# Two-layer adaptively modulated transformer trunk with mixed attention and convolutional MLP

A Trainium2 kernel in Tile, and a series of changes to it. Each change is traced through the code, then its result is given.

The kernel runs two layers over 1280 tokens (1024 sequence, 256 context); the residual stream is kept in the DRAM tile `x_s` and moves through SBUF tiles of [128, 8, n]. Products with `w_ada` give the shift, scale and gate vectors in `mods`; `norms` loads and normalizes token tiles, and `inproj` projects them and stores queries, keys and values in DRAM scratch for `attend`. `prep` and `mlp` then apply the output projection and the gated MLP to groups of columns. `wunit` splits fp32 weights into a high and a low part, and `mm3` adds three products per pair in PSUM, whose eight banks are divided among `psA`, `psS`, `psT` and `psD`. The framework derives every semaphore from tile accesses, and tiles of one tag take their slots in code order at their first write.

## The inputs

The reference program's inputs, by name, type and shape:

~~~text
x: float32 [1, 1024, 1024]
c: float32 [1, 1024]
ctx: float32 [1, 256, 1024]
c_ctx: float32 [1024]
w_ada: float32 [2, 1024, 6144]
b_ada: float32 [2, 6144]
norm1_g: float32 [2, 1024]
norm2_g: float32 [2, 1024]
w_in: float32 [2, 1024, 2048]
a_ws: float32 [2, 4, 128, 128]
a_bs: float32 [2, 4, 128]
b_qnorm: float32 [2, 64]
b_knorm: float32 [2, 64]
b_sink: float32 [2, 8]
c_qnorm: float32 [2, 32]
c_knorm: float32 [2, 32]
c_lam: float32 [2, 4, 32]
c_subln: float32 [2, 64]
w_out: float32 [2, 1024, 1024]
w_up: float32 [2, 1024, 5632]
conv_w: float32 [2, 3, 1, 5632]
conv_b: float32 [2, 5632]
w_down: float32 [2, 2816, 1024]
~~~

## The kernel

This version passes the check below. Parts that the changes do not touch are left out, as marked.

~~~python
import math
from contextlib import ExitStack
import numpy as np
import concourse.bass as bass
import concourse.tile as tile
from concourse import mybir
from concourse._compat import with_exitstack
F32 = mybir.dt.float32
F32R = mybir.dt.float32r
BF16 = mybir.dt.bfloat16
AF = mybir.ActivationFunctionType
ALU = mybir.AluOpType
AX = mybir.AxisListType
PSUM = bass.MemoryType.PSUM
DRAM = bass.MemoryType.DRAM
HK = (16, 13, 20, 12)
WD = ("dppp", "pdpd", "dppp", "dddd")
NE = ("pd", "d", "pd", "pd", "p")
AD = "mmmmd"
AN = "am"
NF = (4, 4, 4, 4, 3, 3)
NH = (14, 20)
P = 128
D = 1024
KT = D // P
SEQ = 1024
LC = 256
NT = SEQ + LC
NLT = SEQ // P
DEPTH = 2
DFF = 2816
NFF = DFF // P
EPS = 1e-6
NEG = -1.0e30
CK, BK, CQ, BQ = 0, 256, 384, 640
NQK = 1152
KEYS = {"ck": (CK, 256, 32), "bk": (BK, 128, 64), "cq": (CQ, 256, 32), "bq": (BQ, 512, 64)}
TERMS = ((0, 0), (0, 1), (1, 0))
@with_exitstack
def trunk(ctx: ExitStack, tc: tile.TileContext, a: dict):
    nc = tc.nc
    act, dve, pool, pe, sp = nc.scalar, nc.vector, nc.gpsimd, nc.tensor, nc.sync
    def mkpool(name, bufs, side="left", space=None):
        kw = {"space": space} if space is not None else {}
        return tc.alloc_tile_pool(name=name, bufs=bufs, side=side, reuse_waits="tile", **kw)
    const = ctx.enter_context(tc.tile_pool(name="const", bufs=1))
    dram = ctx.enter_context(tc.tile_pool(name="dram", bufs=1, space=DRAM))
    wr = ctx.enter_context(tc.tile_pool(name="wr", bufs=3))
    ws = ctx.enter_context(tc.tile_pool(name="ws", bufs=3))
    sm = ctx.enter_context(tc.tile_pool(name="sm", bufs=4))
    cst = const.tile([P, 2 * P + 8], F32, name="cst")
# ... lines 52 to 55 left out
    cbf = const.tile([P, 3 * P], BF16, name="cbf")
    ident_bf, mask_l, mask_u = cbf[:, 0:P], cbf[:, P:2 * P], cbf[:, 2 * P:3 * P]
    NR = 42
    cols = const.tile([P, NR], F32, name="cols")
    bcol = const.tile([P, DEPTH, 48], F32, name="bcol")
    mods = const.tile([P, DEPTH, 48, 2], F32, name="mods")
    amod = const.tile([P, DEPTH, 2, KT, 2], F32, name="amod")
    cw = const.tile([P, DEPTH, 4, 2 * NFF], F32, name="cw")
    bsh = const.tile([P, DEPTH, 4], F32, name="bsh")
    sg = const.tile([P, DEPTH], F32, name="sg")
    nsink = const.tile([P, DEPTH, 8], F32, name="nsink")
    nlam = const.tile([P, DEPTH], F32, name="nlam")
    cpad = const.tile([P, KT, 32], F32, name="cpad")
    four = const.tile([P, 32], F32, name="four")
    st = {"wd": 0}
    wb = {"zs": 4, "sq": 3, "kn": 3, "st": 2}
    xh = const.tile([P, KT], F32, name="xh")
    hal = const.tile([P, 2, KT, 2], F32R, name="hal")
    x_s = dram.tile([P, KT, NT], F32, name="x_s")
    qk_s = {(L, cb): dram.tile([2, n, NT], F32, name=f"qk_s{cb}{L}") for L in range(DEPTH)
            for cb, n in ((3, 256), (2, 384), (1, 512))}
    vb_s = [dram.tile([P, NT // P, P], F32, name=f"vb_s{L}") for L in range(DEPTH)]
    vc_s = [dram.tile([P, 4, NT // P, 64], F32, name=f"vc_s{L}") for L in range(DEPTH)]
    o_s = [dram.tile([2, D, NT], F32, name=f"o_s{L}") for L in range(DEPTH)]
    tab_s = {(L, k): dram.tile([NT, 2, KEYS[k][2]], F32, name=f"tab_{k}{L}") for L in range(DEPTH) for k in KEYS}
    E_ = {'p': pool, 'd': dve}
    def bcast_row(ap1, n):
        return ap1.rearrange("(o n) -> o n", o=1).to_broadcast([P, n])
    def sub(eng, lo, src, hi):
        eng.tensor_tensor(out=lo, in0=src, in1=hi.bitcast(F32), op=ALU.subtract)
    def wunit(src, nk, ncol, ws=ws, eng=pool):
        raw = wr.tile([P, nk, ncol], F32, tag="raw", name="raw")
        sp.dma_start(out=raw, in_=src.rearrange("(k p) c -> p k c", p=P))
        hl = ws.tile([P, 2, nk, ncol], F32R, tag="ws", name="wsp")
        act.activation(out=hl[:, 0], in_=raw, func=AF.Copy)
        if eng is pool and nk * ncol > 512:
            for k in range(nk):
                sub(eng, hl[:, 1, k], raw[:, k], hl[:, 0, k])
        else:
            sub(eng, hl[:, 1], raw, hl[:, 0])
        return hl
    def mm3(ps, w, h, nk, stat_w=True, first=True, last=True):
        for k in range(nk):
            for q, (i, j) in enumerate(TERMS):
                s = first and k == 0 and q == 0
                e = last and k == nk - 1 and q == 2
                if stat_w:
                    pe.matmul(ps, w(i, k), h(j, k), start=s, stop=e)
                else:
                    pe.matmul(ps, h(i, k), w(j, k), start=s, stop=e)
    def mod_chunk(L, ch, mkps, mkpt, ev, mkraw):
        ps = mkps()
        for c in range(2):
            for kth in range(2):
                raw = mkraw()
                c0 = ch * 512 + c * 256
                sp.dma_start(out=raw, in_=a["w_ada"][L, kth * 512:kth * 512 + 512, c0:c0 + 256]
                             .rearrange("(k p) c -> p k c", p=P))
                for j in range(4):
                    pe.matmul(ps[32 * j:32 * j + 32, c * 256:c * 256 + 256], cpad[:, 4 * kth + j, :], raw[:, j, :],
                              start=(kth == 0), stop=(kth == 1))
        dve.tensor_copy(ev, ps)
        pt = mkpt()
        for c in range(4):
            pe.transpose(pt[:, c * P:c * P + P], ev[:, c * P:c * P + P], ident)
        md = mods[:, L, ch * 4:ch * 4 + 4, :]
        dve.tensor_reduce(out=md, in_=pt.rearrange("p (c j s) -> p c s j", j=4, s=32)[:, :, 0:2, :], axis=AX.X,
                          op=ALU.add)
        dve.tensor_tensor(out=md, in0=md, in1=bcol[:, L, ch * 4:ch * 4 + 4].unsqueeze(2).to_broadcast([P, 4, 2]),
                          op=ALU.add)
    def mod_wide(L, ch, ns, mkraw, mkacc, mktr):
        acc = [mkacc() for _ in range(ns)]
        for j in range(4):
            raw = mkraw()
            sp.dma_start(out=raw, in_=a["w_ada"][L, j * 256:j * 256 + 256, ch * 512:ch * 512 + 512]
                         .rearrange("(k p) c -> p k c", p=P))
            for k in range(2):
                for s in range(ns):
                    c1 = cpad[:, 2 * j + k, s:s + 1]
                    if j == 0 and k == 0:
                        dve.tensor_scalar(out=acc[s], in0=raw[:, k], scalar1=c1, scalar2=None, op0=ALU.mult)
                    else:
                        dve.scalar_tensor_tensor(out=acc[s], in0=raw[:, k], scalar=c1, in1=acc[s],
                                                        op0=ALU.mult, op1=ALU.add)
        for s in range(ns):
            tr = mktr()
            dve.transpose(tr, acc[s])
            dve.tensor_reduce(out=st["modr"][:, :, ch, :, s].rearrange("p b m -> p m b"),
                              in_=tr.rearrange("p (m b j) -> p m b j", b=4, j=32), axis=AX.X, op=ALU.add)
    def mod_sum(L, c0, c1, ns, mkps):
        ps = mkps()
        n = (c1 - c0) * 4 * ns
# ... lines 148 to 150 left out
        dve.tensor_tensor(out=mods[:, L, 4 * c0:4 * c1, 0:ns], in0=ps[:, 0:n].rearrange("p (c s) -> p c s", s=ns),
                          in1=bcol[:, L, 4 * c0:4 * c1].unsqueeze(2).to_broadcast([P, 4 * (c1 - c0), ns]), op=ALU.add)
    def mod_scale(L, which):
        g = cols[:, 16 * L + 8 * which:16 * L + 8 * which + 8]
        c0 = 8 + 24 * which
        for s in range(2 - L * which):
            dve.scalar_tensor_tensor(out=amod[:, L, which, :, s], in0=mods[:, L, c0:c0 + 8, s], scalar=1.0,
                                     in1=g, op0=ALU.add, op1=ALU.mult)
    def norm_tile(L, which, src, s, hi, lo, mkps, mkbig, f=None, ss=None, eng=pool, add='a'):
        ms = sm.tile([P, 2], F32, tag="nms", name="nms")
        if ss is None:
            sq = mkbig()
            act.activation(out=sq, in_=src, func=AF.Square)
            red = sm.tile([P, P], F32, tag="red", name="red", bufs=1)
            dve.tensor_reduce(out=red, in_=sq.rearrange("p k t -> p t k"), axis=AX.X, op=ALU.add)
            ps = mkps()
            pe.transpose(ps[:, 0:P], red, ident)
            ss = ms[:, 0:1]
            dve.tensor_reduce(out=ss, in_=ps[:, 0:P], axis=AX.X, op=ALU.add)
        dve.tensor_scalar(out=ms[:, 1:2], in0=ss, scalar1=1.0 / D, scalar2=EPS, op0=ALU.mult, op1=ALU.add)
        rs = sm.tile([P, 1], F32, tag="nrs", name="nrs")
        pool.tensor_tensor(out=rs, in0=ms[:, 1:2], in1=mhalf[:, 0:1], op=ALU.pow)
        dg = sm.tile([P, P], F32, tag="dg", name="dg", bufs=2)
        dve.tensor_scalar(out=dg, in0=ident, scalar1=rs, scalar2=None, op0=ALU.mult)
        bc = mkps()
        pe.matmul(bc[:, 0:P], ones, dg, start=True, stop=True)
        f = mkbig() if f is None else f
        dve.tensor_tensor(out=f, in0=src, in1=bc[:, 0:P].unsqueeze(1).to_broadcast([P, KT, P]), op=ALU.mult)
        for k in range(KT):
            sc, sh = amod[:, L, which, k, s:s + 1], mods[:, L, 24 * which + k, s:s + 1]
            if add == 'd' or (add == 'm' and k % 2):
                dve.tensor_scalar(out=f[:, k], in0=f[:, k], scalar1=sc, scalar2=sh, op0=ALU.mult, op1=ALU.add)
            else:
                act.activation(out=f[:, k], in_=f[:, k], func=AF.Identity, scale=sc, bias=sh)
        act.activation(out=hi, in_=f, func=AF.Copy)
        sub(eng, lo, f, hi)
    def setup_c(ini, ips):
        cc = ini.tile([16, P], F32, name="cc")
        sp.dma_start(out=cc[0:8], in_=a["c"][0].rearrange("(k p) -> k p", p=P))
        sp.dma_start(out=cc[8:16], in_=a["c_ctx"].rearrange("(k p) -> k p", p=P))
        pr = ips()
        pe.transpose(pr[:, :16], cc, ident[:16, :16])
        th = ini.tile([P, 2, 16], F32, name="th")
        dve.tensor_copy(th[:, 0], pr[:, :16])
        act.activation(out=th[:, 1], in_=th[:, 0], func=AF.Tanh, scale=0.5)
        dve.scalar_tensor_tensor(out=th[:, 1], in0=th[:, 1], scalar=1.0, in1=th[:, 0], op0=ALU.add, op1=ALU.mult)
        dve.memset(cpad, 0.0)
        dve.tensor_reduce(out=four, in_=ident.rearrange("p (a i) -> p i a", i=32), axis=AX.X, op=ALU.add)
        for s in range(2):
            dve.tensor_scalar(out=cpad[:, :, s], in0=th[:, 1, 8 * s:8 * s + 8], scalar1=0.5, scalar2=None,
                              op0=ALU.mult)
        brow = ini.tile([96, P], F32, name="brow")
        sp.dma_start(out=brow, in_=a["b_ada"].rearrange("l (m p) -> (l m) p", p=P))
        pb = ips()
        pe.transpose(pb[:, :96], brow, ident[:96, :96])
        dve.tensor_copy(bcol, pb[:, :96].rearrange("p (l m) -> p l m", l=2))
    def setup(ini, ips):
        rows = ini.tile([NR, P], F32, name="rows")
        for L in range(DEPTH):
            sp.dma_start(out=rows[16 * L:16 * L + 8], in_=a["norm1_g"][L].rearrange("(k p) -> k p", p=P))
            sp.dma_start(out=rows[16 * L + 8:16 * L + 16], in_=a["norm2_g"][L].rearrange("(k p) -> k p", p=P))
            sp.dma_start(out=rows[32 + 4 * L:36 + 4 * L], in_=a["a_bs"][L])
            for h in range(2):
                sp.dma_start(out=rows[40 + L:41 + L, 64 * h:64 * h + 64], in_=a["c_subln"][L:L + 1, :])
        pr = ips()
        pe.transpose(pr[:, :NR], rows, ident[:NR, :NR])
        dve.tensor_copy(cols, pr[:, :NR])
    def load_wst(L, p, tag, mkp):
        wsr = p.tile([P, 512], F32, tag=tag, name="wsr", bufs=wb["zs"])
# ... lines 220 to 223 left out
        wst = st["wst"] = p.tile([P, 4, P], F32, tag="wst", name="wst", bufs=1)
        dve.tensor_copy(wst, pw.rearrange("p (g q) -> p g q", g=4))
    def setup2(ini, L, mkp):
        if L == 0:
            mk = ini.tile([P, 3 * P], F32, name="mk")
            sp.dma_start(out=mk, in_=a["k_mask"])
            dve.tensor_copy(cbf, mk)
            dve.tensor_scalar(out=bsh, in0=cols[:, 32:40].rearrange("p (l g) -> p l g", l=2), scalar1=0.5,
                              scalar2=None, op0=ALU.mult)
        for nm, d in (("c", 32), ("b", 64)):
            base = ini.tile([P, 2, NT // P, d], F32, tag=f"base{nm}", name="tbase")
            sp.dma_start(out=base, in_=a[f"k_rope_{nm}"].rearrange("(i p) c d -> p c i d", p=P))
            for w in "kq":
                gt = ini.tile([P, 2, d], F32, tag="gt", name="gt", bufs=2)
                sp.dma_start(out=gt[:, 0], in_=bcast_row(a[f"{nm}_{w}norm"][L], d))
                if w == "q":
                    dve.tensor_scalar(out=gt[:, 0], in0=gt[:, 0], scalar1=float(d) ** -0.5, scalar2=None,
                                      op0=ALU.mult)
                gg = gt.rearrange("p c (a b f) -> p c a b f", a=2, b=2)
                for b in range(2):
                    dve.tensor_copy(gg[:, 1, :, b, :], gg[:, 0, :, 1 - b, :])
                tb = ini.tile([P, 2, NT // P, d], F32, tag="tb", name="tb")
                for c in range(2):
                    E_["dp"[L]].tensor_tensor(out=tb[:, c], in0=base[:, c],
                                       in1=gt[:, c].unsqueeze(1).to_broadcast([P, NT // P, d]), op=ALU.mult)
                for c in range(2):
                    sp.dma_start(out=tab_s[L, nm + w][:, c].rearrange("(i p) d -> p i d", p=P), in_=tb[:, c])
        li = 0.8 - 0.6 * math.exp(-0.3 * L)
        dve.tensor_scalar(out=sg[:, L:L + 1], in0=cols[:, 40 + L:41 + L], scalar1=1.0 - li, scalar2=None,
                          op0=ALU.mult)
        snk = ini.tile([P, 8], F32, tag="snk", name="snk")
        sp.dma_start(out=snk, in_=bcast_row(a["b_sink"][L], 8))
        dve.tensor_scalar(out=nsink[:, L, :], in0=snk, scalar1=-1.0, scalar2=None, op0=ALU.mult)
        lp = ini.tile([P, 4, 32], F32, tag="lp", name="lp")
        sp.dma_start(out=lp, in_=bcast_row(a["c_lam"][L].rearrange("m d -> (m d)"), 128)
                     .rearrange("p (m d) -> p m d", m=4))
        pd = ini.tile([P, 2, 32], F32, tag="pd", name="pd")
        dve.tensor_tensor(out=pd, in0=lp[:, 0:4:2, :], in1=lp[:, 1:4:2, :], op=ALU.mult)
        sd = ini.tile([P, 2], F32, tag="sd", name="sd")
        dve.tensor_reduce(out=sd, in_=pd, axis=AX.X, op=ALU.add)
        act.activation(out=sd, in_=sd, func=AF.Exp)
        dve.scalar_tensor_tensor(out=nlam[:, L:L + 1], in0=sd[:, 1:2], scalar=-li, in1=sd[:, 0:1],
                                 op0=ALU.add, op1=ALU.subtract)
        cr = ini.tile([2 * NFF, 4, P], F32, tag="cr", name="cr")
        for j in range(3):
            sp.dma_start(out=cr[:, j, :], in_=a["conv_w"][L, j, 0].rearrange("(f p) -> f p", p=P))
        sp.dma_start(out=cr[:, 3, :], in_=a["conv_b"][L].rearrange("(f p) -> f p", p=P))
        pc = mkp()
        for j in range(4):
            pe.transpose(pc[:, j * 44:j * 44 + 44], cr[:, j, :], ident[:44, :44])
        dve.tensor_copy(cw[:, L], pc[:, :176].rearrange("p (j f) -> p j f", j=4))
        dve.tensor_scalar(out=cw[:, L, :, NFF:], in0=cw[:, L, :, NFF:], scalar1=0.5, scalar2=None, op0=ALU.mult)
    def load_x(i, wk, mkps):
        src = a["x"][0, i * P:i * P + P, :] if i < NLT else a["ctx"][0, (i - NLT) * P:(i - NLT) * P + P, :]
        xin = wk.tile([P, D], F32, tag="xin", name="xin")
        sp.dma_start(out=xin, in_=src)
        xc = wk.tile([P, KT, P], F32, tag="xc", name="xc", bufs=3)
        sq = wk.tile([P, D], F32, tag="nb", name="nb")
        ss = sm.tile([P, 1], F32, tag="xss", name="xss")
        act.activation(out=sq, in_=xin, func=AF.Square, accum_out=ss)
        for g in range(2):
            px = mkps()
            for k in range(4):
                kk = 4 * g + k
                pe.transpose(px[:, k * P:k * P + P], xin[:, kk * P:kk * P + P], ident)
            if g:
                dve.tensor_copy(xc[:, 4:8], px.rearrange("p (k t) -> p k t", k=4))
            else:
                act.activation(out=xc[:, 0:4], in_=px.rearrange("p (k t) -> p k t", k=4), func=AF.Copy)
        sp.dma_start(out=x_s[:, :, i * P:i * P + P], in_=xc)
        return xc, ss
    def reload_x(i, wk):
        xc = wk.tile([P, KT, P], F32, tag="xc", name="xc", bufs=1)
        sp.dma_start(out=xc, in_=x_s[:, :, i * P:i * P + P])
        return xc
    def rms_rope(L, zap, key, ti, wk, kn):
        _, n, d = KEYS[key]
        ns = n // d
        tb = wk.tile([P, 2, 64], F32, tag="tab", name="tab", bufs=2)
        sp.dma_start(out=tb[:, :, :d], in_=tab_s[L, key][ti * P:ti * P + P])
        sq = wk.tile([P, 512], F32, tag="sq", name="sq", bufs=wb["sq"])
        act.activation(out=sq[:, :n], in_=zap, func=AF.Square)
        ss = sm.tile([P, 2, 8], F32, tag="ss", name="ss")
# ... lines 307 to 309 left out
        rs = sm.tile([P, 8], F32, tag="rs", name="rs")
# ... lines 311 to 313 left out
        r2 = wk.tile([P, 512], F32, tag="sq", name="r2", bufs=wb["sq"])
# ... lines 315 to 324 left out
    def to_scratch(src, nct, wk, mkps, store):
# ... lines 326 to 328 left out
        st = wk.tile([P, 2 * 512], F32R, tag="st", name="st", bufs=wb["st"])
# ... lines 330 to 332 left out
        store(st[:, 0:2 * n].bitcast(F32).rearrange("p (h c t) -> p h c t", h=2, t=P))
    def to_qk(src, nct, L, cb, ti, wk, mkps):
        dst = qk_s[L, cb][:, 0:nct * P, ti * P:ti * P + P]
        def store(st):
# ... lines 337 to 340 left out
        to_scratch(src, nct, wk, mkps, store)
    def inproj_w(L, cb, wx):
        return [wunit(a["w_in"][L, u * 256:u * 256 + 256, cb * 512:cb * 512 + 512], 2, 512, wx if u == 3 else ws,
                      eng=E_[WD[st["wd"]][u]]) for u in range(4)]
    def inproj(L, cb, tiles, hts, wk, wx, mkz, mkps, ws_=None):
        last = L == DEPTH - 1
        ws_ = ws_ or inproj_w(L, cb, wx)
        for i in tiles:
# ... lines 349 to 352 left out
            zs = wk.tile([P, 512], F32, tag="zs", name="zs", bufs=wb["zs"])
# ... lines 354 to 357 left out
            if cb == 3:
                sp.dma_start(out=vc_s[L][:, :, i, :], in_=z[:, 256:512].rearrange("p (n d) -> p n d", d=64))
                ko = wk.tile([P, 512], F32, tag="kn", name="ko", bufs=wb["kn"])
                rms_rope(L, z[:, 0:256], "ck", i, wk, ko[:, 0:256])
                to_qk(ko, 2, L, 3, i, wk, mkps)
            elif cb == 2:
                sp.dma_start(out=vb_s[L][:, i, :], in_=z[:, 128:256])
                ko = wk.tile([P, 512], F32, tag="kn", name="ko", bufs=wb["kn"])
# ... lines 366 to 371 left out
            elif cb == 1:
                ko = wk.tile([P, 512], F32, tag="kn", name="kn", bufs=wb["kn"])
                rms_rope(L, z, "bq", i, wk, ko)
                to_qk(ko, 4, L, 1, i, wk, mkps)
            else:
                x2 = wk.tile([P, 512], F32, tag="sq", name="x2", bufs=wb["sq"])
# ... lines 378 to 383 left out
                sv_ = wk.tile([P, 512], F32, tag="kn", name="sv_", bufs=wb["kn"])
                act.activation(out=sv_[:, :256], in_=g[:, 256:512], func=AF.Square)
                ss = sm.tile([P, 2, 8], F32, tag="ss", name="ss")
# ... lines 387 to 390 left out
                rs = sm.tile([P, 8], F32, tag="rs", name="rs")
# ... lines 392 to 410 left out
    EW, KB = 642, 3
    def negmax(neg, s_ap, init, acc):
        dve.tensor_scalar(out=neg, in0=s_ap, scalar1=-1.0, scalar2=init, op0=ALU.mult, op1=ALU.min, accum_out=acc)
    def attend(units):
# ... lines 415 to 419 left out
    def units_b(L, tiles, at, mkS, mkT, mkO):
# ... lines 421 to 430 left out
        def unit(g):
            u = {}
            def load():
                if g == 0:
                    V = both["V"] = at.tile([P, 6, P], F32, tag="V", name="Vb", bufs=1)
                    if nwt:
                        sp.dma_start(out=V[:, 0:nwt], in_=vb_s[L][:, w0:w1])
                    sp.dma_start(out=V[:, nwt:nwt + 2], in_=vb_s[L][:, NLT:NLT + 2])
                K = u["K"] = [at.tile([P, NT], F32R, tag="K", name="Kb", bufs=KB) for _ in range(2)]
                twice = lambda ap: ap.unsqueeze(1).to_broadcast([64, 2, ap.shape[-1]])
                for h in range(2):
                    src = qk_s[L, 2][h, 64 * g:64 * g + 64]
                    if nwt:
                        sp.dma_start(out=K[h][:, 0:cc].bitcast(F32), in_=twice(src[:, w0 * P:w1 * P]))
                    sp.dma_start(out=K[h][:, cc:cc + LC].bitcast(F32), in_=twice(src[:, SEQ:NT]))
                qp = at.tile([P, 4, 2 * P], F32R, tag="q", name="qb", bufs=1)
                t0 = tiles[0] * P
                for gg in range(4):
                    r0 = 256 * g + 64 * gg
                    sp.dma_start(out=qp[:, gg, 0:nq * P].bitcast(F32),
                                 in_=qk_s[L, 1][:, r0:r0 + 64, t0:t0 + nq * P].rearrange("h d t -> d h t"))
                u["q"] = [qp[:, :, ti * P:ti * P + P] for ti in range(nq)]
            def scores():
                K, q = u["K"], u["q"]
                u["dg"] = dgs = [at.tile([P, 4, P], F32, tag="dgb", name="dgb", bufs=2) for _ in tiles]
                lss = [sm.tile([P, 4], F32, tag="ls", name="ls") for _ in tiles]
                for hp in range(2):
                    pp = []
                    for ti, n in enumerate(tiles):
# ... lines 460 to 463 left out
                        pb = at.tile([P, 2, EW], F32, tag="e", name="pb", bufs=4)
# ... lines 465 to 467 left out
                        for j in range(2):
                            hd = 4 * g + 2 * hp + j
                            dve.tensor_copy(pb[:, j, nk:nk + 1], nsink[:, L, hd:hd + 1])
                            nms.append(sm.tile([P, 2], F32, tag="nm", name="nm"))
                        for j in range(2 if nw else 0):
                            hd = 4 * g + 2 * hp + j
                            lhs = q[ti][:, 2 * hp + j, :]
                            S = mkS()
# ... lines 476 to 483 left out
                        S = mkS()
# ... lines 485 to 490 left out
                        for j in range(2):
                            hd = 4 * g + 2 * hp + j
                            e = pb[:, j]
                            negmax(e[:, nw * P:nk], S[:, j * LC:j * LC + LC],
                                   nms[j][:, 0:1] if nw else nsink[:, L, hd:hd + 1], nms[j][:, 1:2])
                            act.activation(out=e[:, :nk + 1], in_=e[:, :nk + 1], func=AF.Exp, scale=-1.0,
                                           bias=nms[j][:, 1:2], accum_out=ls[:, 2 * hp + j:2 * hp + j + 1])
                        l2 = ls[:, 2 * hp:2 * hp + 2]
                        dve.reciprocal(out=l2, in_=l2)
                        for j in (2 * hp, 2 * hp + 1):
                            dve.tensor_scalar(out=dgs[ti][:, j], in0=ident, scalar1=ls[:, j:j + 1], scalar2=None,
                                              op0=ALU.mult)
                    outputs(hp, pp)
            def outputs(hp, pp):
                V = both["V"]
# ... lines 506 to 509 left out
                for kk in range(max(len(x_[1]) for x_ in info) + 1):
                    tis = [ti for ti in range(nq) if kk < len(info[ti][1])]
                    new = None
                    if tis:
# ... lines 514 to 518 left out
                        PT = at.tile([P, 512], F32, tag="PT", name="PT", bufs=3)
# ... lines 520 to 538 left out
                ob = at.tile([P, 512], F32, tag="PT", name="ob", bufs=3)
                act.activation(out=ob[:np_], in_=po[:np_], func=AF.Copy)
                dve.tensor_tensor(out=ob[:np_], in0=bc[:np_], in1=ob[:np_], op=ALU.mult)
                st = [at.tile([P, 512], F32R, tag="PT", name="stb", bufs=3) for _ in range(2)]
# ... lines 543 to 551 left out
    def units_c(L, hd, groups, at, mkS, mkT, mkO):
# ... lines 553 to 557 left out
        def unit(gi, tiles):
            nq = len(tiles)
            u = {}
            def load():
                if gi == 0:
                    K = head["K"] = [at.tile([P, NT], F32R, tag="K", name="Kc", bufs=KB) for _ in range(2)]
                    for m in range(2):
                        r0 = hd * 64 + 32 * m
                        for r in range(2):
                            sp.dma_start(out=K[m][64 * r:64 * r + 64, :nk].bitcast(F32),
                                         in_=qk_s[L, 3][:, r0:r0 + 32, k0:NT].rearrange("h d t -> d h t"))
                    V = head["V"] = at.tile([P, NT // P, 64], F32, tag="V", name="Vc", bufs=1)
                    sp.dma_start(out=V[:, :nkt], in_=vc_s[L][:, hd, k0 // P:])
                q = u["q"] = at.tile([P, 2, 2 * P], F32R, tag="qc", name="qc", bufs=2)
                t0 = tiles[0] * P
                for m in range(2):
                    r0 = 128 + hd * 64 + 32 * m
                    for r in range(2):
                        src = qk_s[L, 2][r, r0:r0 + 32, t0:t0 + nq * P]
                        sp.dma_start(out=q[64 * r:64 * r + 64, m, :nq * P].bitcast(F32),
                                     in_=src.unsqueeze(1).to_broadcast([32, 2, nq * P]))
            def scores():
                K, q = head["K"], u["q"]
                l1 = u["l1"] = sm.tile([P, 2, 2], F32, tag="l1", name="l1")
                Ps = []
                for ti in range(nq):
                    es = []
                    for m in range(2):
                        nm = sm.tile([P, 3], F32, tag="nmc", name="nmc")
                        e = at.tile([P, 2 * EW], F32, tag="e", name="ec", bufs=4)
                        acc = 3.0e38
                        for c, o in enumerate(range(0, nk, 512)):
                            w_ = min(512, nk - o)
                            S = mkS()
# ... lines 592 to 597 left out
                    rho = sm.tile([P, 2], F32, tag="rho", name="rho")
# ... lines 599 to 605 left out
            def outputs(Ps):
                V = head["V"]
                po = mkO()
                todo = [(q0, ti) for q0 in range(0, nkt, 4) for ti in range(nq)]
                PTs, ready = {}, []
                def pv():
                    q0 = ready.pop(0)
                    nb = min(4, nkt - q0)
                    for b in range(nb):
                        for ti in range(nq):
                            pe.matmul(po[64 * ti:64 * ti + 64, 0:P], V[:, q0 + b, :],
                                      PTs[q0, ti][:, b * P:b * P + P],
                                      start=(q0 + b == 0), stop=(q0 + b == nkt - 1))
                    return nb * 233.0
                for q0, ti in todo:
                    nb = min(4, nkt - q0)
                    tp = mkT()
                    for b in range(nb):
                        pe.transpose(tp[:, b * P:b * P + P], Ps[ti][:, (q0 + b) * P:(q0 + b) * P + P], ident)
                    PT = PTs[q0, ti] = at.tile([P, 512], F32, tag="PT", name="PT", bufs=3)
                    act.activation(out=PT[:, :nb * P], in_=tp[:, :nb * P], func=AF.Copy)
                    cost = nb * 107.0
                    if ready:
                        cost += pv()
                    if ti == nq - 1:
                        ready.append(q0)
                pv()
                nr = 64 * nq
                on = at.tile([P, P], F32, tag="on", name="on")
                act.activation(out=on[:nr], in_=po[:nr, 0:P], func=AF.Copy)
                tail(on)
            def tail(on):
# ... lines 638 to 641 left out
                oq = at.tile([P, P], F32, tag="on", name="oq")
                act.activation(out=oq[:, :nr], in_=tq[:, :nr], func=AF.Copy)
                tq = oq
                o2 = at.tile([P, P], F32, tag="on", name="o2")
                act.activation(out=o2[:, :nr], in_=tq[:, :nr], func=AF.Square)
                ss = sm.tile([P, 2], F32, tag="css", name="css")
                dve.tensor_reduce(out=ss[:, :nq], in_=o2[:, :nr].rearrange("p (s d) -> p s d", d=64), axis=AX.X,
                                  op=ALU.add)
                rl = sm.tile([P, 2], F32, tag="rl", name="rl")
# ... lines 651 to 655 left out
                rs = sm.tile([P, 2], F32, tag="crs", name="crs")
                pool.tensor_tensor(out=rs[:, :nq], in0=ss[:, :nq], in1=mhalf[:, :nq], op=ALU.pow)
                dve.tensor_tensor(out=rs[:, :nq], in0=rs[:, :nq], in1=rl[:, :nq], op=ALU.mult)
                o3 = at.tile([P, P], F32, tag="on", name="o3")
# ... lines 660 to 664 left out
                st = at.tile([P, 2, P], F32R, tag="stc", name="stc", bufs=1)
# ... lines 666 to 673 left out
        return [unit(gi, t) for gi, t in enumerate(groups)]
    def attn_b(L, tiles, at, mkS, mkT, mkO):
        attend(units_b(L, tiles, at, mkS, mkT, mkO))
    def attn_c(L, hd, groups, at, mkS, mkT, mkO):
        attend(units_c(L, hd, groups, at, mkS, mkT, mkO))
    def prep_loads(L, G, p):
        wd = G["W"]
        xg = p.tile([P, KT, wd], F32, tag="xg", name="xg", bufs=1)
        oT = p.tile([P, 2, KT, wd], F32R, tag="h", name="oT", bufs=1)
        def load(k):
            for (xc, n, pieces) in G["op"]:
                for (tok, o, m, s) in pieces:
                    for h in range(2):
                        sp.dma_start(out=oT[:, h, k:k + 2, xc + o:xc + o + m].bitcast(F32),
                                     in_=o_s[L][h, k * P:k * P + 2 * P, tok:tok + m].rearrange("(c p) t -> p c t", p=P))
        return xg, oT, [lambda k=k: load(k) for k in range(0, KT, 2)]
    def prep(L, G, p, mp, pl=None):
        wd = G["W"]
        xg, oT, loads = pl or prep_loads(L, G, p)
        while loads:
            loads.pop(0)()
        if G["xh"]:
            dve.tensor_copy(xg[:, :, 0], xh)
        for (xc, n, pieces) in G["op"]:
            for ct in range(KT):
                w = wunit(a["w_out"][L][:, ct * P:ct * P + P], KT, P)
                ps = mkz()
                mm3(ps[:, :n], lambda j, k: w[:, j, k, :], lambda j, k: oT[:, j, k, xc:xc + n], KT)
                for (tok, o, m, s) in pieces:
                    xs = xg[:, ct, xc + o:xc + o + m]
                    sp.dma_start(out=xs, in_=x_s[:, ct, tok:tok + m])
                    dve.scalar_tensor_tensor(out=xs, in0=ps[:, o:o + m], scalar=mods[:, L, 16 + ct, s:s + 1], in1=xs,
                                             op0=ALU.mult, op1=ALU.add)
        hT = p.tile([P, 2, KT, wd], F32R, tag="h", name="h2", bufs=1)
        if G["xh"]:
            dve.tensor_copy(hT[:, :, :, 0:2], hal.bitcast(F32))
        big = lambda: mp.tile([P, KT, P], F32, name="nb", tag="nb", bufs=2)
        for i, (xc, hc, s) in enumerate(G["norm"]):
            norm_tile(L, 1, xg[:, :, xc:xc + P], s, hT[:, 0, :, hc:hc + P], hT[:, 1, :, hc:hc + P], mkU, big,
                      add=AN[L])
        def halo():
            if G["halo"] is not None:
                hc, xc = G["halo"]
                dve.tensor_copy(hal, hT[:, :, :, hc:hc + 2].bitcast(F32))
                dve.tensor_copy(xh, xg[:, :, xc])
        return xg, hT, halo
    GB = 5
    def mlp(L, G, xg, hT, halo, mp, hook=lambda f: None):
        halo()
        segs = G["segs"]
        offs, N = [], 0
        for sgm in segs:
            offs.append(N)
            N += sgm[1]
        WM = N + (N & 1)
        def up(f):
            t2 = []
            for half in range(2):
# ... lines 732 to 735 left out
                t = mp.tile([P, N + (N & 1)], F32, tag=f"t{half}", name="t")
# ... lines 737 to 751 left out
            th = mp.tile([P, N + (N & 1)], F32, tag="th", name="th", bufs=1)
# ... lines 753 to 755 left out
            g = mp.tile([P, 2, WM], F32R, tag="g", name="g", bufs=GB)
            act.activation(out=g[:, 0, :N], in_=tv[:, :N], func=AF.Copy)
            sub(dve, g[:, 1, :N], tv[:, :N], g[:, 0, :N])
            return g
        def down(fs, gs):
            nf = len(fs)
            so = list(zip(segs, offs))
            last = fs[-1] == NFF - 1
            for part, ct in [(q, c) for q in (([i] for i in so) if last else [so]) for c in range(KT)]:
                w = wunit(a["w_down"][L, fs[0] * P:fs[0] * P + nf * P, ct * P:ct * P + P], nf, P)
                for (hc, n, pieces), o in part:
                    ps = mkz()
                    mm3(ps[:, :n], lambda j, k: w[:, j, k, :], lambda j, k: gs[k][:, j, o:o + n], nf)
                    for (b, m, o0, o1, xc, s) in pieces:
                        xs = xg[:, ct, xc:xc + o1 - o0]
                        dve.scalar_tensor_tensor(out=xs, in0=ps[:, b + o0:b + o1], scalar=mods[:, L, 40 + ct, s:s + 1],
                                                 in1=xs, op0=ALU.mult, op1=ALU.add)
# ... lines 773 to 784 left out
    def finish(L, G, xg, mp):
        if L < DEPTH - 1:
            for ct in range(KT):
                for (tok, xc, n) in G["out"]:
                    sp.dma_start(out=x_s[:, ct, tok:tok + n], in_=xg[:, ct, xc:xc + n])
            return
        for (tok, xc, n) in G["out"]:
            for o in range(0, n, P):
                m = min(P, n - o)
                ot = mp.tile([P, KT, P], F32, name="ot", tag="nb", bufs=2)
                for g in range(2):
                    px = mkT()
                    for k in range(4):
                        pe.transpose(px[:m, k * P:k * P + P], xg[:, 4 * g + k, xc + o:xc + o + m], ident)
                    if g:
                        dve.tensor_copy(ot[:m, 4:8], px[:m].rearrange("p (k t) -> p k t", k=4))
                    else:
                        act.activation(out=ot[:m, 0:4], in_=px[:m].rearrange("p (k t) -> p k t", k=4), func=AF.Copy)
                m16 = m - m % 16
                for r0, r1 in ((0, m16), (m16, m)):
                    if r1 > r0:
                        sp.dma_start(out=a["out"][0, tok + o + r0:tok + o + r1, :],
                                     in_=ot[r0:r1].rearrange("p k t -> p (k t)"))
# ... lines 808 to 817 left out
    G1 = [dict(id="a", xh=False, W=256, op=[(0, 256, [(0, 0, 256, 0)])], norm=[(0, 0, 0), (128, 128, 0)],
               halo=(254, 255), segs=[(0, 256, [(0, 256, 0, 255, 0, 0)])], out=[(0, 0, 255)]),
          dict(id="b", xh=True, W=386, op=[(1, 384, [(256, 0, 384, 0)])], norm=nrm(3), halo=(384, 384),
               segs=[(0, 386, [(0, 386, 1, 385, 0, 0)])], out=[(255, 0, 384)]),
          dict(id="c", xh=True, W=386, op=[(1, 384, [(640, 0, 384, 0)])], norm=nrm(3), halo=None,
               segs=[(0, 386, [(0, 386, 1, 386, 0, 0)])], out=[(639, 0, 385)])]
    A1 = [[(2, 3), (4, 5)], [(6, 7)]]
    psA = mkpool("psA", 1, "right", PSUM)
    psS = mkpool("psS", 3, "right", PSUM)
    psT = mkpool("psT", 1, "right", PSUM)
    psD = mkpool("psD", 2, "left", PSUM)
    mkS = lambda: psS.tile([P, 512], F32, tag="S", name="S")
    mkT = lambda: psT.tile([P, 512], F32, tag="T", name="T", bufs=2)
    mkU = lambda: psT.tile([P, 512], F32, tag="T", name="U", bufs=2)
    mkO = lambda: psA.tile([P, 512], F32, tag="O", name="O")
    zc = [0, False]
    def mkz():
        zc[0] += 1
        if zc[1] and zc[0] % 2:
            return psS.tile([P, 512], F32, tag="S", name="zS")
        return psD.tile([P, 512], F32, tag="z", name="z")
    def wide(on):
        zc[1] = on
    def norms(L, tiles, hts, hp, nwk, mk, at=None, pre=None, eng='p', add='a'):
        if at is not None:
            big = lambda: at.tile([P, 2 * EW], F32, tag="e", name="nb", bufs=4)[:, :D].rearrange(
                "p (k t) -> p k t", t=P)
        else:
            big = lambda: nwk.tile([P, KT, P], F32, tag="nb", name="nb", bufs=2 - L)
        def load(i):
            if L == 0:
                return load_x(i, nwk, mk)
            if at is None:
                return reload_x(i, nwk), None
            xc = big()
            sp.dma_start(out=xc, in_=x_s[:, :, i * P:i * P + P])
            return xc, None
        ahead = 1 - L
        q = pre or [load(i) for i in tiles[:ahead]]
        ahead = max(ahead, len(q))
        for n, i in enumerate(tiles):
            q += [load(j) for j in tiles[n + ahead:n + ahead + 1]]
            xc, ss = q[n]
            h = hp.tile([P, 2, KT, P], F32R, tag="h", name="h")
            norm_tile(L, 0, xc, int(i >= NLT), h[:, 0], h[:, 1], mk, big, xc, ss, E_[eng[n % len(eng)]], add[n % len(add)])
            hts[i] = h
    nwk = mkpool("nwk0", 2, "left")
    ini2 = mkpool("ini2", 1, "left")
    ini = mkpool("ini", 1, "right")
    setup_c(ini, mkU)
    def modwide(L, ch, ns, p):
        mod_wide(L, ch, ns, lambda: p.tile([P, 2, 512], F32, tag="mraw", name="mraw", bufs=3),
                 lambda: p.tile([P, 512], F32, tag="mev", name="mev", bufs=2),
                 lambda: p.tile([P, 512], F32, tag="mtr", name="mtr"))
    def modset(L, chs, evp, evt, rawp, rawt, rawb, mkps, mkpt):
        for ch in chs:
            mod_chunk(L, ch, mkps, mkpt, evp.tile([P, 512], F32, tag=evt, name="mev", bufs=wb.get(evt, 1)),
                      lambda: rawp.tile([P, 4, 256], F32, tag=rawt, name="mraw", bufs=rawb))
    modset(0, (2,), ini, "mev", ini, "mraw", 16, mkz, mkU)
    pre = [load_x(i, nwk, mkT) for i in (8, 9)]
    modset(0, (3, 0, 1), ini, "mev", ini, "mraw", 16, mkz, mkU)
    setup(ini, mkU)
    mod_scale(0, 0)
    ini.release()
    hp = mkpool("h0", 8, "right")
    wk = mkpool("wk0", 2, "right")
    wx = mkpool("wx0", 1, "right")
    hts = {}
    def ipset(L, tiles, cbs, wk_=None, wx_=None, w=None):
        for cb in cbs:
            wl = inproj(L, cb, tiles, hts, wk_ or wk, wx_ or wx, mkz, mkU, w)
            w = None
        return wl
    al, be = (8, 9, 0, 1, 2), (3, 4, 5, 6, 7)
    norms(0, al, hts, hp, nwk, mkT, pre=pre, eng=NE[0], add=AD[0])
    setup2(ini2, 0, mkU)
    ipset(0, al, (3, 2))
    norms(0, be, hts, hp, nwk, mkT, eng=NE[1], add=AD[1])
    ini2.release()
    nwk.release()
    load_wst(0, wk, "zs", mkU)
    at = mkpool("at0", 2, "left")
    ipset(0, al, (1,))
    for hd in range(4):
# ... lines 902 to 907 left out
    for hd in range(4):
        attn_c(0, hd, [(0, 1)], at, mkS, mkT, mkO)
    ipset(0, be, (1,))
    modset(0, range(4, 8), wk, "kn", wr, "raw", 3, mkz, mkU)
    ipset(0, be, (0,))
    modset(0, range(8, 12), wk, "kn", wr, "raw", 3, mkz, mkU)
    mod_scale(0, 1)
    wx.release()
    wk.release()
    hp.release()
    def attn(L, tiles):
        for t in tiles:
            attn_b(L, t, at, mkS, mkT, mkO)
        for hd in range(4):
            attn_c(L, hd, tiles, at, mkS, mkT, mkO)
    def ahead(L, G, p, f, at_f, key):
        if f == at_f - 4:
            st["pl"] = prep_loads(L, G, p)
        if at_f - 4 <= f < at_f:
            st["pl"][2].pop(0)()
        if f == at_f:
            st[key] = prep(L, G, p, M, st["pl"])
    M = mkpool("M0", 2, "right")
    X2 = mkpool("X2", 1, "right")
    X1 = mkpool("X1", 1, "right")
    attn(0, [(2, 3)])
    x1 = prep(0, G0[0], X1, M)
    attn(0, [(4, 5), (6, 7)])
    def hook(f):
        ahead(0, G0[1], X2, f, HK[0], "x2")
    mlp(0, G0[0], *x1, M, hook)
    finish(0, G0[0], x1[0], M)
    X1.release()
    at.release()
    X3 = mkpool("X3", 1, "left")
    ini = mkpool("mo0", 1, "right")
    modr = lambda: st.update(modr=ini.tile([P, 4, 12, 4, 2], F32, name="modr"))
    modr()
    def hook(f):
        ahead(0, G0[2], X3, f, HK[1], "x3")
        if f in (0, 3, 6, 9):
            modwide(1, f // 3, 2, ini)
# ... lines 950 to 956 left out
    M = mkpool("M1", 2, "left")
# ... lines 958 to 963 left out
    def hook(f):
        if f < 8:
            modwide(1, 4 + f, 1, ini)
        if f == 3:
            setup2(ini, 1, mkT)
        if f == NH[0]:
            mod_sum(1, 4, 12, 1, mkU)
            mod_scale(1, 0)
            mod_scale(1, 1)
            ini.release()
            st["wd"] = 2
            wb.update({k: 2 for k in wb})
            st["wk"] = mkpool("wk1", 2, "right")
            st["wx"] = mkpool("wx1", 1, "right")
            norms(1, al, hts, hp, nwk, mkT, eng=NE[2], add=AD[2])
        if f == NH[1]:
            ipset(1, al, (2,), st["wk"], st["wx"])
# ... lines 981 to 1004 left out
    M = mkpool("M2", 2, "right")
# ... lines 1006 to 1014 left out
    for hd in range(4):
        attn_c(1, hd, A1[1], at, mkS, mkT, mkO)
    def hook(f):
        ahead(1, G1[1], X2, f, HK[2], "x2")
    mlp(1, G1[0], *x1, M, hook)
    finish(1, G1[0], x1[0], M)
    X1.release()
    at.release()
    X3 = mkpool("X6", 1, "left")
    def hook(f):
        ahead(1, G1[2], X3, f, HK[3], "x3")
    mlp(1, G1[1], *st["x2"], M, hook)
    finish(1, G1[1], st["x2"][0], M)
    wide(True)
    mlp(1, G1[2], *st["x3"], M)
    finish(1, G1[2], st["x3"][0], M)
    X3.release()
    X2.release()
    M.release()
# ... lines 1034 to 1037 left out
_INS = ['x', 'c', 'ctx', 'c_ctx', 'w_ada', 'b_ada', 'norm1_g', 'norm2_g', 'w_in', 'a_ws', 'a_bs', 'b_qnorm',
        'b_knorm', 'b_sink', 'c_qnorm', 'c_knorm', 'c_lam', 'c_subln', 'w_out', 'w_up', 'conv_w', 'conv_b', 'w_down']
def _rope_table(d):
    rows = SEQ // 64
    row = np.repeat(np.arange(rows, dtype=np.float32), 64)
    col = np.tile(np.arange(64, dtype=np.float32), rows)
# ... lines 1044 to 1060 left out
def kernel(**inputs):
# ... lines 1062 to 1067 left out
    for n, v in src.items():
        arrays[f"in_{n}_dram"] = v
        aps[n] = nc.dram_tensor(f"in_{n}_dram", v.shape, mybir.dt.from_np(v.dtype), kind="ExternalInput").ap()
    aps["out"] = nc.dram_tensor("out_0_dram", (1, SEQ, D), F32, kind="ExternalOutput").ap()
# ... lines 1072 to 1076 left out
~~~

## The check

Each version is built for the chip and then run in the instruction-level simulator with its race detector on. The run must end, and the outputs must be finite and agree with the reference within bounds. A version can fail by a data race (a PSUM bank conflict among them), a semaphore race, a deadlock, NaN or inf, wrong values, a read of memory that it has not written, or a refusal by the build. The simulator fills memory that was never written with NaN and refuses most reads of bytes that still belong to an earlier tile. Tile gives a tile its slot at its first write; tiles of one tag take their slots in the order in which the code first writes them, while other ready work may be reordered; a deadlock over slots is found when the kernel is built.

## Change 1, to the kernel above

~~~diff
--- before.py
+++ after.py
@@ -15,7 +15,7 @@
 DRAM = bass.MemoryType.DRAM
 HK = (16, 13, 20, 12)
 WD = ("dppp", "pdpd", "dppp", "dddd")
-NE = ("pd", "d", "pd", "pd", "p")
+NE = ("dd", "d", "pd", "pd", "p")
 AD = "mmmmd"
 AN = "am"
 NF = (4, 4, 4, 4, 3, 3)
@@ -105,15 +105,13 @@
                     pe.matmul(ps, h(i, k), w(j, k), start=s, stop=e)
     def mod_chunk(L, ch, mkps, mkpt, ev, mkraw):
         ps = mkps()
-        for c in range(2):
-            for kth in range(2):
-                raw = mkraw()
-                c0 = ch * 512 + c * 256
-                sp.dma_start(out=raw, in_=a["w_ada"][L, kth * 512:kth * 512 + 512, c0:c0 + 256]
-                             .rearrange("(k p) c -> p k c", p=P))
-                for j in range(4):
-                    pe.matmul(ps[32 * j:32 * j + 32, c * 256:c * 256 + 256], cpad[:, 4 * kth + j, :], raw[:, j, :],
-                              start=(kth == 0), stop=(kth == 1))
+        for q in range(4):
+            raw = mkraw()
+            sp.dma_start(out=raw, in_=a["w_ada"][L, q * 256:q * 256 + 256, ch * 512:ch * 512 + 512]
+                         .rearrange("(k p) c -> p k c", p=P))
+            for i in range(2):
+                j = 2 * (q % 2) + i
+                pe.matmul(ps[32 * j:32 * j + 32, :], cpad[:, 2 * q + i, :], raw[:, i, :], start=(q < 2), stop=(q >= 2))
         dve.tensor_copy(ev, ps)
         pt = mkpt()
         for c in range(4):
@@ -156,7 +154,7 @@
         for s in range(2 - L * which):
             dve.scalar_tensor_tensor(out=amod[:, L, which, :, s], in0=mods[:, L, c0:c0 + 8, s], scalar=1.0,
                                      in1=g, op0=ALU.add, op1=ALU.mult)
-    def norm_tile(L, which, src, s, hi, lo, mkps, mkbig, f=None, ss=None, eng=pool, add='a'):
+    def norm_front(src, mkps, mkbig, f=None, ss=None):
         ms = sm.tile([P, 2], F32, tag="nms", name="nms")
         if ss is None:
             sq = mkbig()
@@ -176,6 +174,8 @@
         pe.matmul(bc[:, 0:P], ones, dg, start=True, stop=True)
         f = mkbig() if f is None else f
         dve.tensor_tensor(out=f, in0=src, in1=bc[:, 0:P].unsqueeze(1).to_broadcast([P, KT, P]), op=ALU.mult)
+        return f
+    def norm_back(L, which, f, s, hi, lo, eng=pool, add='a'):
         for k in range(KT):
             sc, sh = amod[:, L, which, k, s:s + 1], mods[:, L, 24 * which + k, s:s + 1]
             if add == 'd' or (add == 'm' and k % 2):
@@ -184,6 +184,8 @@
                 act.activation(out=f[:, k], in_=f[:, k], func=AF.Identity, scale=sc, bias=sh)
         act.activation(out=hi, in_=f, func=AF.Copy)
         sub(eng, lo, f, hi)
+    def norm_tile(L, which, src, s, hi, lo, mkps, mkbig, f=None, ss=None, eng=pool, add='a'):
+        norm_back(L, which, norm_front(src, mkps, mkbig, f, ss), s, hi, lo, eng, add)
     def setup_c(ini, ips):
         cc = ini.tile([16, P], F32, name="cc")
         sp.dma_start(out=cc[0:8], in_=a["c"][0].rearrange("(k p) -> k p", p=P))
@@ -264,6 +266,7 @@
         act.activation(out=sd, in_=sd, func=AF.Exp)
         dve.scalar_tensor_tensor(out=nlam[:, L:L + 1], in0=sd[:, 1:2], scalar=-li, in1=sd[:, 0:1],
                                  op0=ALU.add, op1=ALU.subtract)
+    def setup3(ini, L, mkp):
         cr = ini.tile([2 * NFF, 4, P], F32, tag="cr", name="cr")
         for j in range(3):
             sp.dma_start(out=cr[:, j, :], in_=a["conv_w"][L, j, 0].rearrange("(f p) -> f p", p=P))
@@ -823,12 +826,12 @@
                segs=[(0, 386, [(0, 386, 1, 386, 0, 0)])], out=[(639, 0, 385)])]
     A1 = [[(2, 3), (4, 5)], [(6, 7)]]
     psA = mkpool("psA", 1, "right", PSUM)
-    psS = mkpool("psS", 3, "right", PSUM)
+    psS = mkpool("psS", 2, "right", PSUM)
     psT = mkpool("psT", 1, "right", PSUM)
     psD = mkpool("psD", 2, "left", PSUM)
     mkS = lambda: psS.tile([P, 512], F32, tag="S", name="S")
     mkT = lambda: psT.tile([P, 512], F32, tag="T", name="T", bufs=2)
-    mkU = lambda: psT.tile([P, 512], F32, tag="T", name="U", bufs=2)
+    mkU = lambda: psT.tile([P, 512], F32, tag="U", name="U")
     mkO = lambda: psA.tile([P, 512], F32, tag="O", name="O")
     zc = [0, False]
     def mkz():
@@ -854,15 +857,18 @@
             return xc, None
         ahead = 1 - L
         q = pre or [load(i) for i in tiles[:ahead]]
-        ahead = max(ahead, len(q))
+        ahead = 2 if pre else ahead
         for n, i in enumerate(tiles):
-            q += [load(j) for j in tiles[n + ahead:n + ahead + 1]]
+            q += [load(j) for j in tiles[len(q):n + ahead + 1]]
             xc, ss = q[n]
             h = hp.tile([P, 2, KT, P], F32R, tag="h", name="h")
-            norm_tile(L, 0, xc, int(i >= NLT), h[:, 0], h[:, 1], mk, big, xc, ss, E_[eng[n % len(eng)]], add[n % len(add)])
+            if ss != "done":
+                norm_front(xc, mk, big, xc, ss)
+            norm_back(L, 0, xc, int(i >= NLT), h[:, 0], h[:, 1], E_[eng[n % len(eng)]], add[n % len(add)])
             hts[i] = h
     nwk = mkpool("nwk0", 2, "left")
     ini2 = mkpool("ini2", 1, "left")
+    wx = mkpool("wx0", 1, "right")
     ini = mkpool("ini", 1, "right")
     setup_c(ini, mkU)
     def modwide(L, ch, ns, p):
@@ -872,16 +878,17 @@
     def modset(L, chs, evp, evt, rawp, rawt, rawb, mkps, mkpt):
         for ch in chs:
             mod_chunk(L, ch, mkps, mkpt, evp.tile([P, 512], F32, tag=evt, name="mev", bufs=wb.get(evt, 1)),
-                      lambda: rawp.tile([P, 4, 256], F32, tag=rawt, name="mraw", bufs=rawb))
+                      lambda: rawp.tile([P, 2, 512], F32, tag=rawt, name="mraw", bufs=rawb))
     modset(0, (2,), ini, "mev", ini, "mraw", 16, mkz, mkU)
+    setup(ini, mkU)
     pre = [load_x(i, nwk, mkT) for i in (8, 9)]
     modset(0, (3, 0, 1), ini, "mev", ini, "mraw", 16, mkz, mkU)
-    setup(ini, mkU)
     mod_scale(0, 0)
+    w3 = inproj_w(0, 3, wx)
+    pre.append(load_x(0, nwk, mkT))
     ini.release()
     hp = mkpool("h0", 8, "right")
     wk = mkpool("wk0", 2, "right")
-    wx = mkpool("wx0", 1, "right")
     hts = {}
     def ipset(L, tiles, cbs, wk_=None, wx_=None, w=None):
         for cb in cbs:
@@ -891,7 +898,8 @@
     al, be = (8, 9, 0, 1, 2), (3, 4, 5, 6, 7)
     norms(0, al, hts, hp, nwk, mkT, pre=pre, eng=NE[0], add=AD[0])
     setup2(ini2, 0, mkU)
-    ipset(0, al, (3, 2))
+    ipset(0, al, (3, 2), w=w3)
+    setup3(ini2, 0, mkU)
     norms(0, be, hts, hp, nwk, mkT, eng=NE[1], add=AD[1])
     ini2.release()
     nwk.release()
@@ -912,9 +920,9 @@
     ipset(0, be, (0,))
     modset(0, range(8, 12), wk, "kn", wr, "raw", 3, mkz, mkU)
     mod_scale(0, 1)
-    wx.release()
     wk.release()
     hp.release()
+    wx.release()
     def attn(L, tiles):
         for t in tiles:
             attn_b(L, t, at, mkS, mkT, mkO)
@@ -966,6 +974,7 @@
             modwide(1, 4 + f, 1, ini)
         if f == 3:
             setup2(ini, 1, mkT)
+            setup3(ini, 1, mkT)
         if f == NH[0]:
             mod_sum(1, 4, 12, 1, mkU)
             mod_scale(1, 0)
~~~

The change restreams `mod_chunk` weights by row quarters, splits `norm_tile` and `setup2`, gives `mkU` its own PSUM tag, and preloads a third token tile and the first input-projection weights. Two things are to be checked: whether each 32-partition group of `ps` keeps its first partial sum until its second matmul adds to it, and whether `norms` requests a fourth `xc` only after the first one's last reader.

`mod_chunk` now issues eight matmuls into `ps`, whose 512 fp32 columns fill one 2 KiB bank. With `j = 2 * (q % 2) + i`, q = 0 and 1 give each 32-partition group one `start` matmul over all 512 columns; q = 2 and 3 return to the same groups. `cpad[:, 2 * q + i, :]` pairs row blocks j and j + 4. The Trainium skill's page "PSUM — Partial Sum Buffer" limits a first matmul's clearing to the quadrants it writes. Each quadrant is cleared once, before it holds a sum, so the second matmul adds.

`pre` holds tiles 8, 9 and 0 in the three `xc` slots, and `ahead` is 2. At n = 0 `tiles[3:3]` is empty and tile 8 is normalized. At n = 1 `tiles[3:4]` loads tile 1, whose slot waits for tile 8's `sub(eng, lo, f, hi)`, already written. At n = 2 tile 2 follows tile 9 likewise.

PSUM needs 1 + 2 + 2 + 1 + 2 = 8 banks. `wx0`, made before `ini`, `h0` and `wk0`, is released after them.

Verdict: it passes the check.

Result: the version passed the check.

## Change 2, on top of change 1

~~~diff
--- before.py
+++ after.py
@@ -826,12 +826,12 @@
                segs=[(0, 386, [(0, 386, 1, 386, 0, 0)])], out=[(639, 0, 385)])]
     A1 = [[(2, 3), (4, 5)], [(6, 7)]]
     psA = mkpool("psA", 1, "right", PSUM)
-    psS = mkpool("psS", 2, "right", PSUM)
+    psS = mkpool("psS", 3, "right", PSUM)
     psT = mkpool("psT", 1, "right", PSUM)
     psD = mkpool("psD", 2, "left", PSUM)
     mkS = lambda: psS.tile([P, 512], F32, tag="S", name="S")
     mkT = lambda: psT.tile([P, 512], F32, tag="T", name="T", bufs=2)
-    mkU = lambda: psT.tile([P, 512], F32, tag="U", name="U")
+    mkU = lambda: psT.tile([P, 512], F32, tag="T", name="U", bufs=2)
     mkO = lambda: psA.tile([P, 512], F32, tag="O", name="O")
     zc = [0, False]
     def mkz():
@@ -881,11 +881,15 @@
                       lambda: rawp.tile([P, 2, 512], F32, tag=rawt, name="mraw", bufs=rawb))
     modset(0, (2,), ini, "mev", ini, "mraw", 16, mkz, mkU)
     setup(ini, mkU)
-    pre = [load_x(i, nwk, mkT) for i in (8, 9)]
+    def load_norm(i):
+        xc, ss = load_x(i, nwk, mkT)
+        norm_front(xc, mkT, None, xc, ss)
+        return xc, "done"
+    pre = [load_norm(i) for i in (8, 9)]
     modset(0, (3, 0, 1), ini, "mev", ini, "mraw", 16, mkz, mkU)
     mod_scale(0, 0)
     w3 = inproj_w(0, 3, wx)
-    pre.append(load_x(0, nwk, mkT))
+    pre.append(load_norm(0))
     ini.release()
     hp = mkpool("h0", 8, "right")
     wk = mkpool("wk0", 2, "right")
~~~

The change runs `norm_front` on the three preloaded tiles right after `load_x`, marks them "done", and returns `mkU` to the "T" tag with three `psS` buffers. Two things are to be checked: whether `x_s` receives each `xc` before its in-place scaling, which must happen exactly once, and whether the two "T" slots serve `px`, `bc` and the `mkU` tiles in code order without a wait cycle.

`load_x` ends with the DMA from `xc` to `x_s`; `norm_front(xc, mkT, None, xc, ss)` comes after it. There `src` and `f` are both `xc`, so the in-place `dve.tensor_tensor(out=f, in0=src, ...)` overwrites what the DMA reads, and the tracked write-after-read dependence holds it until that DMA completes. Tiles 8, 9 and 0 carry "done", so `if ss != "done":` skips them. Tiles 1 and 2 carry an `ss` tile and are scaled at n = 3 and 4. Each tile is scaled once, after its copy left.

The "T" tiles around the preload come as `px`, `px`, `bc` for 8, the same for 9, three `pt`, then `px`, `px`, `bc` for 0. The `px` copies write one of three free `xc` slots, `bc` feeds the multiply, and `pt` feeds a reduce into `md`; no reader needs a later "T" tile.

In `norms`, the `px` of tiles 1 and 2 need the `xc` slots of 8 and 9. `norm_back` frees those at n = 0 and 1 and takes no PSUM tile. Banks total 1 + 3 + 2 + 2 = 8.

Verdict: it passes the check.

Result: the version passed the check.

## Change 3, on top of change 1

~~~diff
--- before.py
+++ after.py
@@ -109,9 +109,11 @@
             raw = mkraw()
             sp.dma_start(out=raw, in_=a["w_ada"][L, q * 256:q * 256 + 256, ch * 512:ch * 512 + 512]
                          .rearrange("(k p) c -> p k c", p=P))
-            for i in range(2):
-                j = 2 * (q % 2) + i
-                pe.matmul(ps[32 * j:32 * j + 32, :], cpad[:, 2 * q + i, :], raw[:, i, :], start=(q < 2), stop=(q >= 2))
+            for c in range(2):
+                for i in range(2):
+                    j = 2 * (q % 2) + i
+                    pe.matmul(ps[32 * j:32 * j + 32, c * 256:c * 256 + 256], cpad[:, 2 * q + i, :],
+                              raw[:, i, c * 256:c * 256 + 256], start=(q < 2), stop=(q >= 2))
         dve.tensor_copy(ev, ps)
         pt = mkpt()
         for c in range(4):
@@ -154,7 +156,7 @@
         for s in range(2 - L * which):
             dve.scalar_tensor_tensor(out=amod[:, L, which, :, s], in0=mods[:, L, c0:c0 + 8, s], scalar=1.0,
                                      in1=g, op0=ALU.add, op1=ALU.mult)
-    def norm_front(src, mkps, mkbig, f=None, ss=None):
+    def norm_tile(L, which, src, s, hi, lo, mkps, mkbig, f=None, ss=None, eng=pool, add='a'):
         ms = sm.tile([P, 2], F32, tag="nms", name="nms")
         if ss is None:
             sq = mkbig()
@@ -174,8 +176,6 @@
         pe.matmul(bc[:, 0:P], ones, dg, start=True, stop=True)
         f = mkbig() if f is None else f
         dve.tensor_tensor(out=f, in0=src, in1=bc[:, 0:P].unsqueeze(1).to_broadcast([P, KT, P]), op=ALU.mult)
-        return f
-    def norm_back(L, which, f, s, hi, lo, eng=pool, add='a'):
         for k in range(KT):
             sc, sh = amod[:, L, which, k, s:s + 1], mods[:, L, 24 * which + k, s:s + 1]
             if add == 'd' or (add == 'm' and k % 2):
@@ -184,8 +184,6 @@
                 act.activation(out=f[:, k], in_=f[:, k], func=AF.Identity, scale=sc, bias=sh)
         act.activation(out=hi, in_=f, func=AF.Copy)
         sub(eng, lo, f, hi)
-    def norm_tile(L, which, src, s, hi, lo, mkps, mkbig, f=None, ss=None, eng=pool, add='a'):
-        norm_back(L, which, norm_front(src, mkps, mkbig, f, ss), s, hi, lo, eng, add)
     def setup_c(ini, ips):
         cc = ini.tile([16, P], F32, name="cc")
         sp.dma_start(out=cc[0:8], in_=a["c"][0].rearrange("(k p) -> k p", p=P))
@@ -857,14 +855,12 @@
             return xc, None
         ahead = 1 - L
         q = pre or [load(i) for i in tiles[:ahead]]
-        ahead = 2 if pre else ahead
+        ahead = max(ahead, len(q))
         for n, i in enumerate(tiles):
-            q += [load(j) for j in tiles[len(q):n + ahead + 1]]
+            q += [load(j) for j in tiles[n + ahead:n + ahead + 1]]
             xc, ss = q[n]
             h = hp.tile([P, 2, KT, P], F32R, tag="h", name="h")
-            if ss != "done":
-                norm_front(xc, mk, big, xc, ss)
-            norm_back(L, 0, xc, int(i >= NLT), h[:, 0], h[:, 1], E_[eng[n % len(eng)]], add[n % len(add)])
+            norm_tile(L, 0, xc, int(i >= NLT), h[:, 0], h[:, 1], mk, big, xc, ss, E_[eng[n % len(eng)]], add[n % len(add)])
             hts[i] = h
     nwk = mkpool("nwk0", 2, "left")
     ini2 = mkpool("ini2", 1, "left")
~~~

The change splits each `mod_chunk` matmul into two 256-column halves, folds `norm_front` and `norm_back` back into `norm_tile`, and sets the `norms` lookahead to `max(ahead, len(q))`. Two things are to be checked: whether every column of `ps` still holds its first partial sum when the `q >= 2` matmul accumulates onto it, and whether each load in `norms` can obtain an `xc` slot without depending on later-written work that it blocks.

At q = 0, c = 0 writes `ps[0:32, 0:256]` with `start`, then c = 1 writes `ps[0:32, 256:512]` with `start`, in the same bank and quadrant. By the Trainium skill's page "PSUM — Partial Sum Buffer", that second start clears the bits of the whole 2 KiB bank there. The q = 2 matmul onto columns 0 to 255 therefore overwrites their first partial sum. This fault needs an ordered program; slots are settled while the build is still ordering one, so the next fault is met first.

`pre` fills the three `xc` slots with tiles 8, 9 and 0, and `max(ahead, len(q))` is 3. At n = 0 `tiles[3:4]` loads tile 1 before `norm_tile` for tile 8 is written. Its two `px` take both "T" slots, and both copies out of them write the fourth `xc`.

That `xc` waits for tile 8's `sub(eng, lo, f, hi)`, which follows the multiply by `bc`. `bc` is the third "T" tile that `norms` takes and waits for a `px`, and each `px` waits for that `xc`. The circle closes. The `dg` of tiles 8 and 9 fill their two slots behind it.

Verdict: it deadlocks.

Result: the version deadlocked.

~~~text
DeadlockException: Deadlock detected!
Tile xc_389 (needed by I-398, InstActivation from kernel.py::293) is waiting for a slot of tag 'xc' (without tag= or offset=, a tile's tag is its name) of pool 'nwk0' (bufs=3); all of that tag's slots are held by xc_198, xc_217, xc_363.
Tile T_413 (needed by I-414, InstMatmult from kernel.py::176) is waiting for a slot of tag 'T' (without tag= or offset=, a tile's tag is its name) of pool 'psT' (bufs=2); all of that tag's slots are held by T_393, T_399.
Tile dg_470 (needed by I-471, InstTensorScalarPtr from kernel.py::174) is waiting for a slot of tag 'dg' (without tag= or offset=, a tile's tag is its name) of pool 'sm' (bufs=2); all of that tag's slots are held by dg_411, dg_450.
[cut]
~~~

## Change 4, on top of change 1

This one passes the check and is taken as given; later changes start from it.

~~~diff
--- before.py
+++ after.py
@@ -154,7 +154,7 @@
         for s in range(2 - L * which):
             dve.scalar_tensor_tensor(out=amod[:, L, which, :, s], in0=mods[:, L, c0:c0 + 8, s], scalar=1.0,
                                      in1=g, op0=ALU.add, op1=ALU.mult)
-    def norm_front(src, mkps, mkbig, f=None, ss=None):
+    def norm_tile(L, which, src, s, hi, lo, mkps, mkbig, f=None, ss=None, eng=pool, add='a'):
         ms = sm.tile([P, 2], F32, tag="nms", name="nms")
         if ss is None:
             sq = mkbig()
@@ -174,8 +174,6 @@
         pe.matmul(bc[:, 0:P], ones, dg, start=True, stop=True)
         f = mkbig() if f is None else f
         dve.tensor_tensor(out=f, in0=src, in1=bc[:, 0:P].unsqueeze(1).to_broadcast([P, KT, P]), op=ALU.mult)
-        return f
-    def norm_back(L, which, f, s, hi, lo, eng=pool, add='a'):
         for k in range(KT):
             sc, sh = amod[:, L, which, k, s:s + 1], mods[:, L, 24 * which + k, s:s + 1]
             if add == 'd' or (add == 'm' and k % 2):
@@ -184,8 +182,6 @@
                 act.activation(out=f[:, k], in_=f[:, k], func=AF.Identity, scale=sc, bias=sh)
         act.activation(out=hi, in_=f, func=AF.Copy)
         sub(eng, lo, f, hi)
-    def norm_tile(L, which, src, s, hi, lo, mkps, mkbig, f=None, ss=None, eng=pool, add='a'):
-        norm_back(L, which, norm_front(src, mkps, mkbig, f, ss), s, hi, lo, eng, add)
     def setup_c(ini, ips):
         cc = ini.tile([16, P], F32, name="cc")
         sp.dma_start(out=cc[0:8], in_=a["c"][0].rearrange("(k p) -> k p", p=P))
@@ -862,9 +858,7 @@
             q += [load(j) for j in tiles[len(q):n + ahead + 1]]
             xc, ss = q[n]
             h = hp.tile([P, 2, KT, P], F32R, tag="h", name="h")
-            if ss != "done":
-                norm_front(xc, mk, big, xc, ss)
-            norm_back(L, 0, xc, int(i >= NLT), h[:, 0], h[:, 1], E_[eng[n % len(eng)]], add[n % len(add)])
+            norm_tile(L, 0, xc, int(i >= NLT), h[:, 0], h[:, 1], mk, big, xc, ss, E_[eng[n % len(eng)]], add[n % len(add)])
             hts[i] = h
     nwk = mkpool("nwk0", 2, "left")
     ini2 = mkpool("ini2", 1, "left")
~~~

## Change 5, on top of change 4

~~~diff
--- before.py
+++ after.py
@@ -853,9 +853,9 @@
             return xc, None
         ahead = 1 - L
         q = pre or [load(i) for i in tiles[:ahead]]
-        ahead = 2 if pre else ahead
+        ahead = max(ahead, len(q))
         for n, i in enumerate(tiles):
-            q += [load(j) for j in tiles[len(q):n + ahead + 1]]
+            q += [load(j) for j in tiles[n + ahead:n + ahead + 1]]
             xc, ss = q[n]
             h = hp.tile([P, 2, KT, P], F32R, tag="h", name="h")
             norm_tile(L, 0, xc, int(i >= NLT), h[:, 0], h[:, 1], mk, big, xc, ss, E_[eng[n % len(eng)]], add[n % len(add)])
~~~

The change sets the lookahead in `norms` to `max(ahead, len(q))` and loads one tile at that distance in each iteration. Two things are to be checked: whether the three `xc` buffers suffice for the tiles loaded before the first `norm_tile` is written, and whether the `px` tiles of such a load can leave the two "T" slots before `norm_tile` needs one for `bc`.

`pre` arrives in `norms` with tiles 8, 9 and 0, and each holds one of the three `xc` slots of `nwk0`. `len(q)` is 3, so `max(ahead, len(q))` makes `ahead` 3. At n = 0 the slice `tiles[3:4]` calls `load(1)` above the first `norm_tile` call. Four `xc` tiles are thus written before any is normalized. The fourth gets a slot when a holder's last reader, `sub(eng, lo, f, hi)`, has run, and tile 8's comes first.

Inside that load, `px` for g = 0 and g = 1 are transposed into the two "T" slots. Their readers are `act.activation(out=xc[:, 0:4], ...)` and `dve.tensor_copy(xc[:, 4:8], ...)`, and both write the fourth `xc`, so neither can run and both slots stay held.

`norm_tile` for tile 8 next asks `mk` for `bc`, the third "T" tile that `norms` takes. It waits for a `px`; the `px` waits for the fourth `xc`; that `xc` waits for tile 8's `sub`, which follows the multiply by `bc`. The circle is closed. The `dg` tiles of 8 and 9 wait for their `bc` matmuls, so tile 0's finds both `dg` slots taken.

Verdict: it deadlocks.

Result: the version deadlocked.

~~~text
DeadlockException: Deadlock detected!
Tile dg_438 (needed by I-439, InstTensorScalarPtr from kernel.py::172) is waiting for a slot of tag 'dg' (without tag= or offset=, a tile's tag is its name) of pool 'sm' (bufs=2); all of that tag's slots are held by dg_379, dg_418.
Tile xc_357 (needed by I-366, InstActivation from kernel.py::291) is waiting for a slot of tag 'xc' (without tag= or offset=, a tile's tag is its name) of pool 'nwk0' (bufs=3); all of that tag's slots are held by xc_190, xc_209, xc_331.
Tile T_381 (needed by I-382, InstMatmult from kernel.py::174) is waiting for a slot of tag 'T' (without tag= or offset=, a tile's tag is its name) of pool 'psT' (bufs=2); all of that tag's slots are held by T_361, T_367.
[cut]
~~~
